# A change to a kernel

A Trainium2 kernel in raw Bass. Each change is traced through the code before it is run; then its result is given, and at the end why.

## The inputs

From the reference program:

~~~python
D_MODEL = 1024
BATCH = 1
SEQ = 1024
DEPTH = 1
CONV_WIDTH = D_MODEL
CONV_K = 3
N_Q_HEADS = 16
N_KV_HEADS = 4
HEAD_DIM = 64
ATTN_WIDTH = N_Q_HEADS * HEAD_DIM
KV_WIDTH = N_KV_HEADS * HEAD_DIM
WINDOW = 128
BLOCK = 128
N_BRANCHES = 2
EPS = 1e-6
NEG_INF = -1e30
IN_SIZES = (CONV_WIDTH, CONV_WIDTH, CONV_WIDTH, CONV_WIDTH,
            ATTN_WIDTH, KV_WIDTH, KV_WIDTH, ATTN_WIDTH,
            N_BRANCHES * D_MODEL)
IN_COLS = sum(IN_SIZES)
SPLIT_POINTS = tuple(int(c) for c in np.cumsum(IN_SIZES)[:-1])
N_MIXERS = 2
N_ATTN_LAYERS = (DEPTH + N_MIXERS - 1) // N_MIXERS
N_SSM_LAYERS = DEPTH // N_MIXERS
ATTN_HEAD_DIM = 64
ATTN_HEADS = D_MODEL // ATTN_HEAD_DIM
Q_BLOCK = 128
SSM_EXPAND = 2
SSM_D_INNER = SSM_EXPAND * D_MODEL
SSM_HEAD_DIM = 64
SSM_HEADS = SSM_D_INNER // SSM_HEAD_DIM
SSM_GROUPS = 8
SSM_STATE = 128
SSM_CONV = 4
SSM_CHUNK = 128
SSM_XBC = SSM_D_INNER + 2 * SSM_GROUPS * SSM_STATE
FFN_DIM = 2816
FFN_CONV = 3
PLE_DIM = 256
LN_EPS = 1e-5
def setup_inputs(seed=0):
    out = dict(first_inputs(seed))
    for name, value in second_inputs(seed + 1).items():
        if name != "x":
            out[name + "_2"] = value
    return out
def setup_inputs(seed=0):
    import zlib
    import numpy as np
    out = dict(_drawn_inputs(seed))
    spreads = {}
    factors = {'q_norm_g': 8.0,
     'k_norm_g': 8.0,
     'sinks': 200.0,
     'gate_b': 8.0,
     'ln_mix_b_2': 2.84,
     'ffn_conv_b_2': 8.0,
     'ln_ffn_b_2': 2.953,
     'ple_b_gate_2': 23.955}
    for name, (base, spread) in spreads.items():
        noise = np.random.default_rng([zlib.crc32(name.encode()), seed]).standard_normal(out[name].shape)
        drawn = base * np.exp(spread * noise) if base else spread * noise
        out[name] = __import__('jax').numpy.asarray(drawn.astype(out[name].dtype))
    for name, factor in factors.items():
        out[name] = (out[name] * factor).astype(out[name].dtype)
    return out
~~~

## The kernel

This version passes the check below. Parts that the changes do not touch are left out, as marked.

~~~python
from contextlib import ExitStack
import numpy as np
import concourse.bass as bass
import concourse.mybir as mybir
F32 = mybir.dt.float32
F32R = mybir.dt.float32r
ALU = mybir.AluOpType
ACT = mybir.ActivationFunctionType
AX = mybir.AxisListType.X
P = 128
D = 1024
S = 1024
KT = D // P
HALF = 512
# ... lines 15 to 18 left out
FT = FFN // P
NGRP = FT // 2
PLE_KT = 2
NEG = -1e30
SCALE = DH ** -0.5
ALPHA = 2.0 ** 0.25
# ... lines 25 to 28 left out
U_PAIR = U_SWA + 5
U_AOUT = U_PAIR + 3 * NPAIR - 1
U_OUT = U_AOUT + KT
# ... lines 32 to 42 stand in the diff
O_PLE = T_FFN + 4 * NGRP
O_GATE = O_PLE + KT
C_NORM = 0
C_CONV = C_NORM + KT
C_QG = C_CONV + 3 * KT
C_KG = C_QG + 1
C_GATEB = C_KG + 1
C_FCW = C_GATEB + 2 * KT
C_FCB = C_FCW + 3 * FT
C_LN1G = C_FCB + FT
C_LN1B = C_LN1G + KT
C_LN2G = C_LN1B + KT
C_LN2B = C_LN2G + KT
C_PLEB = C_LN2B + KT
C_BF = C_PLEB + KT
C_SINK = C_BF + 1
# ... lines 59 to 65 stand in the diff
        self.sq = sem(n + "_sq")
        self.sq_used = sem(n + "_sq_used")
        self.std = sem(n + "_std")
        self.rstd = sem(n + "_rstd")
        self.y = sem(n + "_y")
        self.yb = sem(n + "_yb")
        self.hi = sem(n + "_hi")
        self.lo = sem(n + "_lo")
# ... lines 74 to 94 left out
        self.hi = sem(n + "_hi")
        self.lo = sem(n + "_lo")
# ... lines 97 to 110 left out
def build(nc, xT, weights, cols, pT, out, t_scr, g_scr, c_scr):
    ctx = ExitStack()
    with ctx:
# ... lines 114 to 128 left out
        feat_mean = fixed("feat_mean", [P, P], F32)
        cst = fixed("cst", [P, N_COLS], F32)
        eps_rms = fixed("eps_rms", [P, 1], F32)
        eps_ln = fixed("eps_ln", [P, 1], F32)
# ... lines 133 to 139 left out
        a_hi = fixed("a_hi", [P, KT, S], F32R)
        a_lo_at = top[0]
        a_lo = fixed("a_lo", [P, KT, S], F32R)
        b_hi_at = top[0]
        b_hi = fixed("b_hi", [P, KT, S], F32R)
        b_lo_at = top[0]
        b_lo = fixed("b_lo", [P, KT, S], F32R)
        over_at = top[0]
        def overlay(at, *specs):
            top[0] = at
# ... lines 150 to 156 stand in the diff
        cv_v, cv_u, cv_y, cv_g, cv_o = overlay(over_at, ("cv_v", [P, S], F32), ("cv_u", [P, S + 2], F32),
                                               ("cv_y", [P, S], F32), ("cv_g", [P, S], F32), ("cv_o", [P, S], F32))
        mix_y, mix_g, mix_t = overlay(over_at, ("mix_y", [P, S], F32), ("mix_g", [P, S], F32), ("mix_t", [P, S], F32))
        def psum(name, n):
            return ctx.enter_context(nc.psum_tensor(name, [P, n], F32))
        bank = [psum(f"bank{h}", HALF) for h in range(2)]
        score = [psum(f"score{s}", S) for s in range(2)]
        flip = psum("flip", HALF)
        pv = psum("pv", HALF)
        down_bank = [[score[h][:, m * HALF:(m + 1) * HALF] for m in range(2)] for h in range(2)]
# ... lines 167 to 186 left out
        fq_hi0, fq_lo0, fk_hi0, fk_lo0, fq_hi1, fq_lo1, fk_hi1, fk_lo1 = overlay(
            a_lo_at, *((f"f{x}_{part}{t}", [P, S], F32R) for t in range(2) for x in ("q", "k") for part in ("hi", "lo")))
        f_hi, f_lo = ((fq_hi0, fk_hi0), (fq_hi1, fk_hi1)), ((fq_lo0, fk_lo0), (fq_lo1, fk_lo1))
        (f_o,) = overlay(a_hi_at, ("f_o", [P, KT, S], F32))
        fv, fp0, fp1, fp2, fp_hi, fp_lo, fc0, fc1, f_fold, f_raw = overlay(
            over_at, ("fv", [P, NB, 2, P], F32R), ("fp0", [P, S], F32), ("fp1", [P, S], F32),
# ... lines 193 to 200 stand in the diff
            ("g_sig", [P, S], F32), ("g_out", [P, S], F32))
        def sem(name):
            return ctx.enter_context(nc.semaphore(name))
        cols_in = sem("cols_in")
# ... lines 205 to 207 left out
        w_lo = sem("w_lo")
        tile_done = [sem(f"tile_done{h}") for h in range(2)]
        tile_out = [sem(f"tile_out{h}") for h in range(2)]
        n0, n1, n2 = NormSemaphores(sem, "n0"), NormSemaphores(sem, "n1"), NormSemaphores(sem, "n2")
        sw, fx = AttentionSemaphores(sem, "sw"), AttentionSemaphores(sem, "fx")
        conv_step = sem("conv_step")
        conv_o = sem("conv_o")
# ... lines 215 to 223 left out
        x_in = [sem(f"x_in_{s}") for s in range(2)]
# ... lines 225 to 229 left out
        z_part = sem("z_part")
        ffn_pad = sem("ffn_pad")
        up_conv = sem("up_conv")
        up_gelu = sem("up_gelu")
        up_prod = sem("up_prod")
        up_hi = sem("up_hi")
        up_lo = sem("up_lo")
        down_out = [sem(f"down_out{h}") for h in range(2)]
        z_alpha = sem("z_alpha")
        p_in = sem("p_in")
        ple_hi = sem("ple_hi")
        ple_lo = sem("ple_lo")
# ... lines 242 to 250 left out
        def hs(h):
            return slice(h * HALF, (h + 1) * HALF)
        def col(c):
            return cst[:, bass.ds(c, 1)] if not isinstance(c, int) else cst[:, c:c + 1]
        @block.sync
        def _(sp):
# ... lines 257 to 263 left out
        def _(pool):
# ... lines 265 to 279 left out
            pool.wait_ge(const_made, 10)
            nc.gpsimd.tensor_scalar(ident_r[:], ident[:], 1.0, 1.0, ALU.mult, ALU.mult).then_inc(const_made, 1)
            nc.gpsimd.tensor_scalar(mask_r[:], mask_f[:], 1.0, 1.0, ALU.mult, ALU.mult).then_inc(const_made, 1)
# ... lines 283 to 292 stand in the diff
                    src = raw[b][:].rearrange("p (k c) -> p k c", c=P)
# ... lines 294 to 338 stand in the diff
                    for h in range(2):
# ... lines 340 to 358 stand in the diff
            def flip_v(at, dst, src, h, ready):
                pe.wait_ge(tile_out[h], ready)
                for b in range(4):
                    last = nc.tensor.transpose(dst[:, b * P:(b + 1) * P],
                                               src[:, (4 * h + b) * P:(4 * h + b + 1) * P], ident[:])
                last.then_inc(at.v_flip, 1)
            def part(u, t, slot, h, k, hi, lo):
# ... lines 366 to 372 left out
                for j, (ws, a) in enumerate(((whi, hi), (whi, lo), (wlo, hi))):
                    last = nc.tensor.matmul(bank[0][:], ws[slot][:, k, :], a[:, k, hs(h)],
# ... lines 375 to 464 left out
            def forget_pair(it, pp, fills):
# ... lines 466 to 520 left out
                for s in range(NST):
# ... lines 522 to 524 left out
                    if fills and s < 15:
                        for i in range(8 * (s // 3) + (0, 3, 6)[s % 3], 8 * (s // 3) + (3, 6, 8)[s % 3]):
                            forget_part(it if pp == 0 else it + 1, 1 - pp, i)
# ... lines 528 to 536 stand in the diff
            with pe.Fori(0, KT) as j:
                for c, (hi, lo) in enumerate(((b_hi, b_lo), (a_hi, a_lo))):
                    tile(j * 2 + (U_MIX + c), j * 2 + (U_MIX + c), c, hi, lo)
            for c in range(5):
                u = U_SWA + c
                tile(u, u, u % 2, a_hi, a_lo)
# ... lines 543 to 566 left out
            tile(U_F, U_F, U_F % 2, b_hi, b_lo)
            for i in range(40):
                forget_part(0, 0, i)
            with pe.Fori(0, NPAIR // 2 - 1) as it:
                for pp in range(2):
                    forget_pair(it, pp, True)
            for pp in range(2):
# ... lines 574 to 584 stand in the diff
            def down(u, group, parity, seen):
# ... lines 586 to 632 stand in the diff
                    nc.scalar.activation(dst[:, hs(h)], bank[h][:], ACT.Copy).then_inc(tile_out[h], 1)
            def v_hi(at, v, src, h, n):
                act.wait_ge(at.v_flip, n + 1)
                nc.scalar.activation(v[:, 4 * h:4 * h + 4, :, 0:DH],
                                     src.rearrange("p (b h d) -> p b h d", h=2, d=DH), ACT.Copy).then_inc(at.v_hi, 1)
            def raw_and_square(src, t, n, h, raw, square):
                act.wait_ge(tile_done[h], t + 1)
# ... lines 640 to 653 left out
            def window_pair(it, pp):
# ... lines 655 to 659 left out
                def expo(s):
# ... lines 661 to 663 left out
                    for j in range(4):
                        cols = slice(j * 2 * P, (j + 1) * 2 * P)
                        one = slice(4 * (s % 2) + j, 4 * (s % 2) + j + 1)
                        nc.scalar.activation(sp[s % 2][:, cols], score[s % 2][:, cols], ACT.Exp, bias=neg_max[:, one],
                                             scale=SCALE, accum_out=row_sum[:, one]).then_inc(sw.exp, 1)
# ... lines 669 to 731 left out
            def forget_pair(it, pp, fills):
# ... lines 733 to 740 left out
                def normalise(s):
                    w = (STEPS[s][1] + 1) * P
                    act.wait_ge(fx.inv, st + (s + 1))
                    nc.scalar.activation(fp[s % 3][:, 0:w], fp[s % 3][:, 0:w], ACT.Copy,
                                         scale=row_inv[:, s % 4:s % 4 + 1]).then_inc(fx.prob, 1)
# ... lines 746 to 760 left out
                for s in range(NST):
# ... lines 762 to 769 left out
                    if s % 4 == 3:
                        act.wait_ge(fx.o, gr + s // 4)
                        act.wait_ge(fx.pv, it * 16 + (8 * pp + (s + 1) // 2))
                        nc.scalar.activation(f_fold[0:DH, :], pv[DH:P, :], ACT.Copy).then_inc(fx.fold, 1)
# ... lines 774 to 783 stand in the diff
                for h in range(2):
# ... lines 785 to 790 stand in the diff
                copy_tile(mix_y, j * 2 + U_MIX)
                for h in range(2):
                    act.wait_ge(tile_done[h], j * 2 + (U_MIX + 2))
                    settle()
                    nc.scalar.activation(mix_g[:, hs(h)], bank[h][:], ACT.Sigmoid,
                                         bias=col(j + C_GATEB)).then_inc(tile_out[h], 1)
# ... lines 797 to 863 left out
            for h in range(2):
                act.wait_ge(tile_done[h], U_F + 1)
                nc.scalar.activation(fp0[0:16, hs(h)], bank[h][0:16, :], ACT.Identity,
                                     bias=cst[0:16, C_BF:C_BF + 1]).then_inc(tile_out[h], 1)
# ... lines 868 to 881 left out
            with act.Fori(0, NPAIR // 2 - 1) as it:
                for pp in range(2):
                    forget_pair(it, pp, True)
            for pp in range(2):
                forget_pair(NPAIR // 2 - 1, pp, pp == 0)
# ... lines 887 to 910 stand in the diff
                    up(it * 24 + (T_FFN + 4 + 12 * g), it * 4 + (2 * g + 2), (g + 1) % 2)
            act.wait_ge(up_lo, 2 * FT)
            for k in range(PLE_KT):
                act.dma_start(p_raw[:, k, :], pT[k, :, :]).then_inc(p_in, 16)
# ... lines 915 to 923 stand in the diff
                        act.wait_ge(g_done, 2 * j - 1 + h)
                    act.wait_ge(tile_done[h], T_GATE + j + 1)
                    nc.scalar.activation(g_sig[:, hs(h)], bank[h][:], ACT.Sigmoid, bias=col(C_PLEB + j)).then_inc(tile_out[h], 1)
                act.wait_ge(g_sum, 2 * j + 2)
                act.dma_start(out[j, :, :], g_out[:]).then_inc(out_stored, 16)
            act.wait_ge(out_stored, 16 * KT)
        @block.vector
# ... lines 931 to 952 stand in the diff
                                dst[:, 4 * h:4 * h + 4, :, 0:DH].bitcast(F32), ALU.subtract).then_inc(at.v_lo, 1)
            def normed(n, gain, raw, square):
                dve.wait_ge(sw.q_rstd, n * 2 + 2)
                v.scalar_tensor_tensor(raw[:], raw[:], col(gain), square[:], ALU.mult, ALU.mult).then_inc(sw.q_n, 1)
            def normed_lo(n, hi, lo, raw):
                dve.wait_ge(sw.q_hi, n + 1)
                v.tensor_tensor(lo[:], raw[:], hi[:].bitcast(F32), ALU.subtract).then_inc(sw.q_lo, 1)
# ... lines 960 to 1023 left out
            def forget_pair(it, pp, fills):
                st, ch, gr = it * (2 * NST) + pp * NST, it * (2 * NCH) + pp * NCH, it * 8 + 4 * pp
                following = (it, 1) if pp == 0 else (it + 1, 0)
                def maxima(s):
# ... lines 1028 to 1035 left out
                    v.tensor_tensor_reduce(out=fp[s % 3][:, 0:w], in0=score[s % 2][:, 0:w], in1=fc[hh][:, 0:w],
                                           scale=SCALE, scalar=-3.0e38, op0=ALU.subtract, op1=ALU.max,
# ... lines 1038 to 1056 left out
                for s in range(NST):
# ... lines 1058 to 1065 left out
                    if s % 4 == 3:
                        hh, qb = STEPS[s]
                        dve.wait_ge(fx.fold, gr + (s // 4 + 1))
                        v.tensor_tensor(f_o[hh * DH:(hh + 1) * DH, it * 2 + pp, hs(qb // 4)], pv[0:DH, :],
# ... lines 1070 to 1077 stand in the diff
                    dve.wait_ge(tile_out[h], i * 4 + 1)
                    dve.wait_ge(tile_done[h], i * 4 + 2)
                    v.tensor_tensor(cv_u[:, 2 + h * HALF:2 + (h + 1) * HALF], bank[h][:], cv_v[:, hs(h)],
                                    ALU.mult).then_inc(tile_out[h], 1)
                for h in range(2):
                    dve.wait_ge(tile_out[h], i * 4 + 2)
                v.tensor_scalar(cv_y[:], cv_u[:, 0:S], col(i * 3 + C_CONV), None, ALU.mult).then_inc(conv_step, 1)
# ... lines 1085 to 1156 left out
            with dve.Fori(0, NPAIR // 2 - 1) as it:
# ... lines 1158 to 1160 left out
                forget_pair(NPAIR // 2 - 1, pp, pp == 0)
            for j in range(NPAIR):
                dve.wait_ge(fx.o_hi, j + 1)
# ... lines 1164 to 1183 stand in the diff
                    dve.wait_ge(tile_out[h], before + (2 * c + 2))
                v.tensor_scalar(up_y[:], up_g[:, 0:S], col(f * 3 + C_FCW), col(f + C_FCB), ALU.mult,
                                ALU.add).then_inc(up_conv, 1)
                for k in (1, 2):
                    dve.wait_ge(up_conv, f * 3 + k)
                    v.scalar_tensor_tensor(up_y[:], up_g[:, k:k + S], col(f * 3 + (C_FCW + k)), up_y[:], ALU.mult,
                                           ALU.add).then_inc(up_conv, 1)
            def gated(n, c, parity):
                f = n + c
                dve.wait_ge(up_gelu, f + 1)
                for h in range(2):
                    v.tensor_tensor(up_o[:, hs(h)], up_y[:, hs(h)], up_u[:, hs(h)], ALU.mult).then_inc(up_prod, 1)
                for h in range(2):
                    dve.wait_ge(up_hi, f * 2 + (h + 1))
                    v.tensor_tensor(a_lo[:, 2 * parity + c, hs(h)], up_o[:, hs(h)],
                                    a_hi[:, 2 * parity + c, hs(h)].bitcast(F32), ALU.subtract).then_inc(up_lo, 1)
            def down(t, m):
# ... lines 1201 to 1208 stand in the diff
            dve.wait_ge(z_alpha, KT)
            with dve.Fori(0, (NGRP - 1) // 2) as it:
                for g in range(2):
                    n = it * 4 + (2 * g + 2)
                    before = it * 8 + (T_FFN + 4 + 4 * g)
                    t = it * 24 + (T_FFN + 8 + 12 * g)
                    convolved(before, n, 0)
                    gated(n, 0, (g + 1) % 2)
                    convolved(before, n, 1)
                    for m in range(2):
                        down(t, m)
                    gated(n, 1, (g + 1) % 2)
# ... lines 1221 to 1239 stand in the diff
                for h in range(2):
                    dve.wait_ge(tile_out[h], O_GATE + j + 1)
                    v.tensor_tensor(g_out[:, hs(h)], ple[:, j, hs(h)], g_sig[:, hs(h)], ALU.mult).then_inc(g_done, 1)
                for h in range(2):
                    dve.wait_ge(g_done, 2 * j + h + 1)
                    v.tensor_tensor(g_out[:, hs(h)], g_out[:, hs(h)], z[:, j, hs(h)], ALU.add).then_inc(g_sum, 1)
def lay_out(a):
    a = {k: np.asarray(v) for k, v in a.items()}
    def units(w):
        n = w.shape[1] // P
        return w.reshape(KT, P, n, P).transpose(2, 1, 0, 3).reshape(n, P, KT * P)
# ... lines 1251 to 1261 left out
    seq = []
# ... lines 1263 to 1266 left out
    seq += [k[0], k[1], q[0], v[0], v[1]]
    for p in range(NPAIR):
        seq += ([q[p + 1]] if p + 1 < NPAIR else []) + [z_a[p], g_b[p]]
    seq += [*attn_out, *w_out]
    w2 = a["attn_w_in_2"][0]
    seq += [*units(np.pad(w2[:, 3 * D:], ((0, 0), (0, P - 2 * NPAIR))))]
# ... lines 1273 to 1279 stand in the diff
    for n in range(NGRP):
        seq += [u[2 * n], g[2 * n], u[2 * n + 1], g[2 * n + 1]]
        if n:
            seq += [*down[n - 1]]
    seq += [*down[-1], *quarters(a["ple_w_proj_2"][0]), *units(a["ple_w_gate_2"][0])]
    weights = np.stack(seq)
# ... lines 1286 to 1316 left out
~~~

## The check

Each version is built for the chip and then run in the instruction-level simulator with its race detector on. The run must end, and the outputs must be finite and agree with the reference within bounds. A version can fail by a data race, a semaphore race, a deadlock, NaN or inf, wrong values, a read of memory that it has not written, or a refusal by the build. The simulator fills memory that was never written with NaN and refuses most reads of bytes that still belong to an earlier tile.

## Change 1, to the kernel above

~~~diff
--- before.py
+++ after.py
@@ -32,11 +32,12 @@
 U_F = U_OUT + KT
 U_FOX = U_F + 1
 U_FOUT = U_FOX + 3 * NPAIR
-U_FFN = U_FOUT + KT
+U_FFN = U_FOUT + 2 * KT
 U_PLE = U_FFN + 6 * NGRP
 U_GATE = U_PLE + 2
 U_END = U_GATE + KT
-T_FFN = U_FFN
+T_FOUT = U_FOUT
+T_FFN = T_FOUT + KT
 T_PLE = T_FFN + 12 * NGRP
 T_GATE = T_PLE + KT
 T_END = T_GATE + KT
@@ -59,7 +60,7 @@
 N_COLS = C_SINK + 2 * NPAIR
 class NormSemaphores:
     def __init__(self, sem, n):
-        self.x_in = sem(n + "_x_in")
+        self.x_in = [sem(f"{n}_x_in{h}") for h in range(2)]
         self.acc = sem(n + "_acc")
         self.mean = sem(n + "_mean")
         self.centred = sem(n + "_centred")
@@ -150,7 +151,7 @@
             made = [fixed(*x) for x in specs]
             assert top[0] <= total, (top[0], total)
             return made
-        z, sq0, sq1, nrm, acc = overlay(over_at, ("z", [P, KT, S], F32), ("sq0", [P, S], F32), ("sq1", [P, S], F32),
+        z, sq0, sq1, nrm, acc = overlay(over_at, ("z", [P, KT, S], F32), ("sq0", [P, HALF], F32), ("sq1", [P, HALF], F32),
                                         ("nrm", [P, S], F32), ("acc", [P, S], F32))
         sq = [sq0, sq1]
         (mask_f,) = overlay(b_hi_at, ("mask_f", [P, 3 * P], F32))
@@ -193,8 +194,9 @@
             ("fp2", [P, S], F32), ("fp_hi", [P, NB, 2, P], F32R), ("fp_lo", [P, NB, 2, P], F32R), ("fc0", [P, S], F32), ("fc1", [P, S], F32),
             ("f_fold", [P, HALF], F32), ("f_raw", [P, S], F32))
         fp, fc = (fp0, fp1, fp2), (fc0, fc1)
-        _, up_u, up_g, up_y, up_o = overlay(over_at, ("z_again", [P, KT, S], F32), ("up_u", [P, S], F32),
-                                            ("up_g", [P, S + 2], F32), ("up_y", [P, S], F32), ("up_o", [P, S], F32))
+        *_, up_y, up_o, up_u, up_g = overlay(
+            over_at, ("z_again", [P, KT, S], F32), ("sq_again", [P, 2 * HALF], F32), ("up_y", [P, S], F32),
+            ("up_o", [P, S], F32), ("up_u", [P, S], F32), ("up_g", [P, S + 2], F32))
         (ple,) = overlay(b_hi_at, ("ple", [P, KT, S], F32))
         p_raw, p_hi, p_lo, g_sig, g_out = overlay(
             b_lo_at, ("p_raw", [P, PLE_KT, S], F32), ("p_hi", [P, PLE_KT, S], F32R), ("p_lo", [P, PLE_KT, S], F32R),
@@ -283,10 +285,10 @@
             nc.gpsimd.memset(eps_rms[:], RMS_EPS).then_inc(const_made, 1)
             nc.gpsimd.memset(eps_ln[:], LN_EPS).then_inc(const_made, 1)
             settle = settler(pool)
-            def split(u, slot, freed):
+            def split(u, slot, done, freed):
                 for b in range(2):
-                    if freed is not None and b == 0:
-                        pool.wait_ge(tile_done[1], freed)
+                    if done is not None and b == 0:
+                        pool.wait_ge(done, freed)
                     pool.wait_ge(raw_in[b], u * 16 + 16)
                     settle()
                     hi, lo = whi[slot][:, 4 * b:4 * b + 4, :], wlo[slot][:, 4 * b:4 * b + 4, :]
@@ -294,45 +296,46 @@
                     nc.gpsimd.tensor_scalar(hi, src, 1.0, 1.0, ALU.mult, ALU.mult).then_inc(w_hi, 1)
                     pool.wait_ge(w_hi, u * 2 + (b + 1))
                     nc.gpsimd.tensor_tensor(lo, src, hi.bitcast(F32), ALU.subtract).then_inc(w_lo, 1)
-            split(0, 0, None)
-            split(1, 1, None)
-            assert (U_FFN + 4 - 2) % 2 == 1
-            with pool.Fori(0, (U_FFN + 4 - 3) // 2) as it:
+            split(0, 0, None, 0)
+            split(1, 1, None, 0)
+            assert (U_FOUT + 2 - 2) % 2 == 1
+            with pool.Fori(0, (U_FOUT - 1) // 2) as it:
                 for c in range(2):
-                    split(it * 2 + (2 + c), c, it * 2 + (1 + c))
-            u = U_FFN + 3
-            split(u, u % 2, u - 1)
+                    split(it * 2 + (2 + c), c, tile_done[1], it * 2 + (1 + c))
+            u = U_FOUT + 1
+            split(u, u % 2, tile_done[1], u - 1)
+            with pool.Fori(0, KT) as it:
+                for c in range(2):
+                    u = U_FOUT + 2 + c
+                    split(it * 2 + u, u % 2, tile_done[c], it + (T_FOUT + 1))
+            for c in range(2):
+                u = U_FFN + 2 + c
+                split(u, u % 2, tile_done[1], T_FFN + 1 + c)
             freed = (-1, 0, 1, 2, 3, 4)
             with pool.Fori(0, NGRP - 1) as it:
                 for c in range(6):
-                    split(it * 6 + (U_FFN + 4 + c), (U_FFN + c) % 2, it * 12 + (T_FFN + 4 + freed[c]))
+                    split(it * 6 + (U_FFN + 4 + c), (U_FFN + c) % 2, tile_done[1], it * 12 + (T_FFN + 4 + freed[c]))
             t = T_FFN + 4 + 12 * (NGRP - 1)
             for c, freed in enumerate((t - 4, t, t + 4, t + 8)):
                 u = U_FFN + 4 + 6 * (NGRP - 1) + c
-                split(u, u % 2, freed)
+                split(u, u % 2, tile_done[1], freed)
             for c in range(KT):
                 u = U_GATE + c
-                split(u, u % 2, (T_PLE + 4, T_PLE + 8)[c] if c < 2 else T_GATE + c - 1)
+                split(u, u % 2, tile_done[1], (T_PLE + 4, T_PLE + 8)[c] if c < 2 else T_GATE + c - 1)
         @block.tensor
         def _(pe):
-            def product(psum_ap, w, hi, lo, kts, wk, h):
+            def product(psum_ap, w, hi, lo, kts, wk, h, first=True, final=True):
                 n = len(kts)
                 for i, (kt, k) in enumerate(zip(kts, wk)):
                     for j, (ws, a) in enumerate(((whi, hi), (whi, lo), (wlo, hi))):
                         last = nc.tensor.matmul(psum_ap, ws[w][:, k, :], a[:, kt, hs(h)],
-                                                start=(i == 0 and j == 0), stop=(i == n - 1 and j == 2))
+                                                start=(first and i == 0 and j == 0), stop=(final and i == n - 1 and j == 2))
                 return last
             def tile(u, before, slot, hi, lo):
                 pe.wait_ge(w_lo, u * 2 + 2)
                 for h in range(2):
                     pe.wait_ge(tile_out[h], before)
                     product(bank[h][:], slot, hi, lo, range(KT), range(KT), h).then_inc(tile_done[h], 1)
-            def quarter_tiles(u, before, slot, hi, lo, kts):
-                pe.wait_ge(w_lo, u * 2 + 2)
-                for m in range(4):
-                    for h in range(2):
-                        pe.wait_ge(tile_out[h], before + m)
-                        product(bank[h][:], slot, hi, lo, kts, (2 * m, 2 * m + 1), h).then_inc(tile_done[h], 1)
             def down_tiles(u, group, q, slot, kts):
                 pe.wait_ge(w_lo, u * 2 + 2)
                 for m in range(4 * q, 4 * q + 4):
@@ -340,19 +343,23 @@
                         pe.wait_ge(down_out[h], group * KT + max(m - 1, 0))
                         product(down_bank[h][m % 2], slot, a_hi, a_lo, kts, (2 * (m % 4), 2 * (m % 4) + 1),
                                 h).then_inc(tile_done[h], 1)
-            def norm(ns, mean):
-                if mean:
-                    for h in range(2):
-                        if h == 0:
-                            pe.wait_ge(ns.acc, 2 * KT)
-                        nc.tensor.matmul(score[0][:, hs(h)], feat_mean[:], acc[:, hs(h)],
-                                         start=True, stop=True).then_inc(ns.mean, 1)
-                for j in range(KT):
-                    pe.wait_ge(ns.sq, j + 1)
-                    for h in range(2):
-                        last = nc.tensor.matmul(score[1][:, hs(h)], feat_mean[:], sq[j % 2][:, hs(h)],
-                                                start=(j == 0), stop=(j == KT - 1))
-                    last.then_inc(ns.sq_used, 1)
+            def mean(ns, h):
+                pe.wait_ge(ns.acc, h * KT + KT)
+                nc.tensor.matmul(score[0][:, hs(h)], feat_mean[:], acc[:, hs(h)], start=True, stop=True).then_inc(ns.mean, 1)
+            def squares(ns, h, tiles):
+                for j in tiles:
+                    i = h * KT + j
+                    pe.wait_ge(ns.sq, i + 1)
+                    nc.tensor.matmul(score[1][:, hs(h)], feat_mean[:], sq[i % 2][:], start=(j == 0),
+                                     stop=(j == KT - 1)).then_inc(ns.sq_used, 1)
+            def half(u, before, slot, hi, lo, h, ready=None):
+                pe.wait_ge(w_lo, u * 2 + 2)
+                pe.wait_ge(tile_out[h], before)
+                for k in range(KT):
+                    if ready is not None:
+                        pe.wait_ge(ready, h * KT + k + 1)
+                    last = product(bank[h][:], slot, hi, lo, [k], [k], h, k == 0, k == KT - 1)
+                last.then_inc(tile_done[h], 1)
             def mean_square(n, h, dst, square):
                 pe.wait_ge(sw.q_sq, n * 2 + (h + 1))
                 nc.tensor.matmul(dst, head_mean[:], square[:, hs(h)], start=True, stop=True).then_inc(sw.q_ms, 1)
@@ -528,9 +535,14 @@
                     if s % 2:
                         values(s)
             pe.wait_ge(const_made, 14)
-            norm(n0, False)
-            pe.wait_ge(n0.lo, KT)
-            with pe.Fori(0, KT) as i:
+            for h in range(2):
+                squares(n0, h, range(KT))
+            for h in range(2):
+                for c in range(2):
+                    half(c, c, c, a_hi, a_lo, h, n0.lo)
+            for c in (2, 3):
+                tile(c, c, c % 2, a_hi, a_lo)
+            with pe.Fori(1, KT) as i:
                 for c in range(4):
                     tile(i * 4 + c, i * 4 + c, c % 2, a_hi, a_lo)
             pe.wait_ge(conv_lo, 2 * KT)
@@ -574,11 +586,20 @@
                 forget_pair(NPAIR // 2 - 1, pp, pp == 0)
             pe.wait_ge(tile_out[1], U_FOUT)
             pe.wait_ge(fx.o_lo, NPAIR)
-            with pe.Fori(0, KT // 2) as j:
+            def out_half(j, i, c, h):
+                pe.wait_ge(w_lo, (i + U_FOUT) * 2 + 2)
+                pe.wait_ge(tile_out[c], j + (T_FOUT + h * KT // 2))
+                product(bank[c][:], (U_FOUT + c) % 2, a_lo, a_hi, range(KT), range(KT), h).then_inc(tile_done[c], 1)
+            with pe.Fori(0, KT // 2) as it:
                 for c in range(2):
-                    tile(j * 2 + (U_FOUT + c), j * 2 + (U_FOUT + c), (U_FOUT + c) % 2, a_lo, a_hi)
-            norm(n1, True)
-            pe.wait_ge(n1.lo, KT)
+                    out_half(it, it * 2 + c, c, 0)
+            for j in range(KT):
+                out_half(j // 2, KT + j, j % 2, 1)
+                if j == 0:
+                    mean(n1, 0)
+                elif j <= 4:
+                    squares(n1, 0, (2 * j - 2, 2 * j - 1))
+            mean(n1, 1)
             def up(u, before):
                 for c in range(4):
                     tile(u + c, before + c, (U_FFN + c) % 2, b_hi, b_lo)
@@ -586,47 +607,80 @@
                 pe.wait_ge(up_lo, seen)
                 for q in range(2):
                     down_tiles(u + q, group, q, (U_FFN + q) % 2, (2 * parity, 2 * parity + 1))
-            up(U_FFN, T_FFN)
+            half(U_FFN, T_FFN, U_FFN % 2, b_hi, b_lo, 0, n1.lo)
+            squares(n1, 1, range(KT))
+            half(U_FFN + 1, T_FFN + 1, (U_FFN + 1) % 2, b_hi, b_lo, 0, n1.lo)
+            for c in range(2):
+                half(U_FFN + c, T_FFN + c, (U_FFN + c) % 2, b_hi, b_lo, 1, n1.lo)
+            for c in (2, 3):
+                tile(U_FFN + c, T_FFN + c, (U_FFN + c) % 2, b_hi, b_lo)
             with pe.Fori(0, (NGRP - 1) // 2) as it:
                 for g in range(2):
                     u = U_FFN + 4 + 6 * g
                     up(it * 12 + u, it * 8 + (T_FFN + 4 + 4 * g))
                     down(it * 12 + (u + 4), it * 2 + g, g, it * 8 + 4 * (g + 1))
-            down(U_PLE - 2, NGRP - 1, (NGRP - 1) % 2, 4 * NGRP)
+            pe.wait_ge(up_lo, 4 * NGRP)
+            pe.wait_ge(w_lo, U_PLE * 2)
+            kts = (2 * ((NGRP - 1) % 2), 2 * ((NGRP - 1) % 2) + 1)
+            for h in range(2):
+                for m in range(KT):
+                    pe.wait_ge(down_out[h], (NGRP - 1) * KT + max(m - 1, 0))
+                    product(down_bank[h][m % 2], (U_PLE - 2 + m // 4) % 2, a_hi, a_lo, kts, (2 * (m % 4), 2 * (m % 4) + 1),
+                            h).then_inc(tile_done[h], 1)
+                    if h == 1 and m == 1:
+                        mean(n2, 0)
             pe.wait_ge(ple_lo, PLE_KT)
-            for q in range(2):
-                quarter_tiles(U_PLE + q, O_PLE + 4 * q, (U_PLE + q) % 2, p_hi, p_lo, range(PLE_KT))
-            norm(n2, True)
-            pe.wait_ge(n2.lo, KT)
-            for j in range(KT):
+            def ple_tile(m):
+                u = U_PLE + m // 4
+                if m % 4 == 0:
+                    pe.wait_ge(w_lo, u * 2 + 2)
+                for h in range(2):
+                    pe.wait_ge(tile_out[h], O_PLE + m)
+                    product(bank[h][:], u % 2, p_hi, p_lo, range(PLE_KT), (2 * (m % 4), 2 * (m % 4) + 1),
+                            h).then_inc(tile_done[h], 1)
+            ple_tile(0)
+            mean(n2, 1)
+            ple_tile(1)
+            pe.wait_ge(down_out[1], NGRP * KT)
+            squares(n2, 0, range(KT))
+            ple_tile(2)
+            ple_tile(3)
+            squares(n2, 1, range(KT))
+            for m in range(4, KT):
+                ple_tile(m)
+            for h in range(2):
+                half(U_GATE, O_GATE, U_GATE % 2, a_hi, a_lo, h, n2.lo)
+            for j in range(1, KT):
                 tile(U_GATE + j, O_GATE + j, (U_GATE + j) % 2, a_hi, a_lo)
         @block.scalar
         def _(act):
             settle = settler(act)
             act.dma_start(cst[:], cols).then_inc(cols_in, 16)
-            for j in range(KT):
-                act.dma_start(z[:, j, :], xT[j, :, :]).then_inc(n0.x_in, 16)
-            def norm(ns, mean, hi, bias):
+            for h in range(2):
                 for j in range(KT):
-                    if mean:
-                        act.wait_ge(ns.centred, j + 1)
-                    elif j == 0:
-                        act.wait_ge(ns.x_in, 16 * KT)
-                    if j >= 2:
-                        act.wait_ge(ns.sq_used, j - 1)
-                    nc.scalar.activation(sq[j % 2][:], z[:, j, :], ACT.Square).then_inc(ns.sq, 1)
-                act.wait_ge(ns.sq_used, KT)
-                act.wait_ge(cols_in, 16)
+                    act.dma_start(z[:, j, hs(h)], xT[j, :, hs(h)]).then_inc(n0.x_in[h], 16)
+            def square(ns, h, j, mean):
+                i = h * KT + j
+                if mean:
+                    act.wait_ge(ns.centred, i + 1)
+                else:
+                    act.wait_ge(ns.x_in[h], 16 * KT)
+                if i >= 2:
+                    act.wait_ge(ns.sq_used, i - 1)
+                nc.scalar.activation(sq[i % 2][:], z[:, j, hs(h)], ACT.Square).then_inc(ns.sq, 1)
+            def root(ns, h, eps):
+                act.wait_ge(ns.sq_used, (h + 1) * KT)
                 act.wait_ge(const_made, 14)
-                nc.scalar.activation(nrm[:], score[1][:], ACT.Ln, bias=eps_ln[:] if mean else eps_rms[:]).then_inc(ns.std, 1)
-                act.wait_ge(ns.std, 1)
-                nc.scalar.activation(nrm[:], nrm[:], ACT.Exp, scale=-0.5).then_inc(ns.rstd, 1)
-                for j in range(KT):
-                    act.wait_ge(ns.y, j + 1)
-                    if bias is not None:
-                        nc.scalar.activation(z[:, j, :], z[:, j, :], ACT.Identity, bias=col(bias + j)).then_inc(ns.yb, 1)
-                        act.wait_ge(ns.yb, j + 1)
-                    nc.scalar.activation(hi[:, j, :], z[:, j, :], ACT.Copy).then_inc(ns.hi, 1)
+                nc.scalar.activation(nrm[:, hs(h)], score[1][:, hs(h)], ACT.Ln, bias=eps[:]).then_inc(ns.std, 1)
+                act.wait_ge(ns.std, h + 1)
+                nc.scalar.activation(nrm[:, hs(h)], nrm[:, hs(h)], ACT.Exp, scale=-0.5).then_inc(ns.rstd, 1)
+            def norm_hi(ns, h, j, hi, bias):
+                i = h * KT + j
+                act.wait_ge(ns.y, i + 1)
+                if bias is not None:
+                    nc.scalar.activation(z[:, j, hs(h)], z[:, j, hs(h)], ACT.Identity, bias=col(bias + j)).then_inc(ns.yb, 1)
+                    act.wait_ge(ns.yb, i + 1)
+                nc.scalar.activation(hi[:, j, hs(h)], z[:, j, hs(h)], ACT.Copy).then_inc(ns.hi, 1)
             def copy_tile(dst, t):
                 for h in range(2):
                     act.wait_ge(tile_done[h], t + 1)
@@ -774,10 +828,23 @@
                     if fills and s in (9, 15):
                         act.wait_ge(fx.max, st + (8 if s == 9 else 16))
                         sums_in(*following, s // 15)
-            norm(n0, False, a_hi, None)
-            with act.Fori(0, KT) as i:
-                act.wait_ge(conv_o, i * 2)
-                copy_tile(cv_v, i * 4)
+            for j in range(KT):
+                square(n0, 0, j, False)
+            root(n0, 0, eps_rms)
+            act.wait_ge(cols_in, 16)
+            for j in range(KT):
+                square(n0, 1, j, False)
+                norm_hi(n0, 0, j, a_hi, None)
+            root(n0, 1, eps_rms)
+            def copy_half(dst, t, h):
+                act.wait_ge(tile_done[h], t + 1)
+                nc.scalar.activation(dst[:, hs(h)], bank[h][:], ACT.Copy).then_inc(tile_out[h], 1)
+            act.wait_ge(n0.y, KT + 1)
+            copy_half(cv_v, 0, 0)
+            for j in range(KT):
+                norm_hi(n0, 1, j, a_hi, None)
+            copy_half(cv_v, 0, 1)
+            def conv_tile(i):
                 for h in range(2):
                     act.wait_ge(tile_done[h], i * 4 + 4)
                     nc.scalar.activation(cv_g[:, hs(h)], bank[h][:], ACT.Silu).then_inc(tile_out[h], 1)
@@ -785,6 +852,11 @@
                     act.wait_ge(conv_o, i * 2 + (h + 1))
                     settle()
                     nc.scalar.activation(b_hi[:, i, hs(h)], cv_o[:, hs(h)], ACT.Copy).then_inc(conv_hi, 1)
+            conv_tile(0)
+            with act.Fori(1, KT) as i:
+                act.wait_ge(conv_o, i * 2)
+                copy_tile(cv_v, i * 4)
+                conv_tile(i)
             act.wait_ge(conv_lo, 2 * KT)
             with act.Fori(0, KT) as j:
                 act.wait_ge(mix_done, j * 2)
@@ -887,24 +959,38 @@
             act.wait_ge(fx.o, 4 * NPAIR)
             for j in range(NPAIR):
                 nc.scalar.activation(a_lo[:, j, :], f_o[:, j, :], ACT.Copy).then_inc(fx.o_hi, 1)
-            norm(n1, True, b_hi, C_LN1B)
-            act.wait_ge(n1.lo, KT)
+            def gate_half(t, c, h):
+                act.wait_ge(tile_done[h], t + (2 * c + 2))
+                nc.scalar.activation(up_g[:, 2 + h * HALF:2 + (h + 1) * HALF], bank[h][:], ACT.Copy).then_inc(tile_out[h], 1)
+            for h in range(2):
+                for j in range(KT):
+                    square(n1, h, j, True)
+                if h == 1:
+                    act.wait_ge(n1.lo, KT)
+                    copy_half(up_u, T_FFN, 0)
+                root(n1, h, eps_ln)
+                if h == 1:
+                    act.wait_ge(ffn_pad, 1)
+                    gate_half(T_FFN, 0, 0)
+                for j in range(KT):
+                    norm_hi(n1, h, j, b_hi, C_LN1B)
+            copy_half(up_u, T_FFN, 1)
+            gate_half(T_FFN, 0, 1)
             for j in range(KT):
+                act.wait_ge(n1.lo, KT + j + 1)
                 nc.scalar.activation(z[:, j, :], z[:, j, :], ACT.Copy, scale=ALPHA).then_inc(z_alpha, 1)
             def up(t, n, parity):
                 for c in range(2):
-                    act.wait_ge(up_prod, (n + c) * 2)
-                    copy_tile(up_u, t + 2 * c)
-                    for h in range(2):
-                        act.wait_ge(tile_done[h], t + (2 * c + 2))
-                        nc.scalar.activation(up_g[:, 2 + h * HALF:2 + (h + 1) * HALF], bank[h][:],
-                                             ACT.Copy).then_inc(tile_out[h], 1)
+                    if not isinstance(n, int) or c:
+                        act.wait_ge(up_prod, (n + c) * 2)
+                        copy_tile(up_u, t + 2 * c)
+                        for h in range(2):
+                            gate_half(t, c, h)
                     act.wait_ge(up_conv, (n + c) * 3 + 3)
                     nc.scalar.activation(up_y[:], up_y[:], ACT.Gelu).then_inc(up_gelu, 1)
                     for h in range(2):
                         act.wait_ge(up_prod, (n + c) * 2 + (h + 1))
                         nc.scalar.activation(a_hi[:, 2 * parity + c, hs(h)], up_o[:, hs(h)], ACT.Copy).then_inc(up_hi, 1)
-            act.wait_ge(ffn_pad, 1)
             up(T_FFN, 0, 0)
             with act.Fori(0, (NGRP - 1) // 2) as it:
                 for g in range(2):
@@ -915,9 +1001,25 @@
             act.wait_ge(p_in, 16 * PLE_KT)
             for k in range(PLE_KT):
                 nc.scalar.activation(p_hi[:, k, :], p_raw[:, k, :], ACT.Copy).then_inc(ple_hi, 1)
-            for m in range(KT):
+            for j in range(KT):
+                square(n2, 0, j, True)
+                if j == 1:
+                    for m in range(2):
+                        copy_tile(ple[:, m, :], T_PLE + m)
+            root(n2, 0, eps_ln)
+            for j in range(2):
+                square(n2, 1, j, True)
+            for j in range(KT):
+                norm_hi(n2, 0, j, a_hi, C_LN2B)
+                if j in (3, 5):
+                    copy_tile(ple[:, (j + 1) // 2, :], T_PLE + (j + 1) // 2)
+            for j in range(2, KT):
+                square(n2, 1, j, True)
+            root(n2, 1, eps_ln)
+            for m in range(4, KT):
                 copy_tile(ple[:, m, :], T_PLE + m)
-            norm(n2, True, a_hi, C_LN2B)
+                for j in (2 * m - 8, 2 * m - 7):
+                    norm_hi(n2, 1, j, a_hi, C_LN2B)
             for j in range(KT):
                 for h in range(2):
                     if j:
@@ -931,22 +1033,24 @@
         def _(dve):
             v = nc.vector
             settle = settler(dve)
-            def norm(ns, mean, hi, lo, gain):
-                if mean:
-                    dve.wait_ge(ns.mean, 2)
-                    for j in range(KT):
-                        v.tensor_tensor(z[:, j, :], z[:, j, :], score[0][:], ALU.subtract).then_inc(ns.centred, 1)
-                dve.wait_ge(ns.rstd, 1)
-                def scaled(j):
-                    if mean:
-                        dve.wait_ge(ns.sq, j + 1)
-                    v.scalar_tensor_tensor(z[:, j, :], z[:, j, :], col(gain + j), nrm[:], ALU.mult, ALU.mult).then_inc(ns.y, 1)
-                scaled(0)
-                for j in range(KT):
+            def centre(ns, h, j):
+                dve.wait_ge(ns.mean, h + 1)
+                v.tensor_tensor(z[:, j, hs(h)], z[:, j, hs(h)], score[0][:, hs(h)], ALU.subtract).then_inc(ns.centred, 1)
+            def scaled(ns, h, j, gain):
+                dve.wait_ge(ns.rstd, h + 1)
+                dve.wait_ge(ns.sq, h * KT + j + 1)
+                v.scalar_tensor_tensor(z[:, j, hs(h)], z[:, j, hs(h)], col(gain + j), nrm[:, hs(h)], ALU.mult,
+                                       ALU.mult).then_inc(ns.y, 1)
+            def norm_lo(ns, h, j, hi, lo):
+                dve.wait_ge(ns.hi, h * KT + j + 1)
+                v.tensor_tensor(lo[:, j, hs(h)], z[:, j, hs(h)], hi[:, j, hs(h)].bitcast(F32), ALU.subtract).then_inc(ns.lo, 1)
+            def scaled_and_lo(ns, h, hi, lo, gain, tiles):
+                for j in tiles:
+                    if j == 0:
+                        scaled(ns, h, 0, gain)
                     if j + 1 < KT:
-                        scaled(j + 1)
-                    dve.wait_ge(ns.hi, j + 1)
-                    v.tensor_tensor(lo[:, j, :], z[:, j, :], hi[:, j, :].bitcast(F32), ALU.subtract).then_inc(ns.lo, 1)
+                        scaled(ns, h, j + 1, gain)
+                    norm_lo(ns, h, j, hi, lo)
             def v_lo(at, dst, src, h, n):
                 dve.wait_ge(at.v_hi, n + 1)
                 v.tensor_tensor(dst[:, 4 * h:4 * h + 4, :, DH:P], src.rearrange("p (b h d) -> p b h d", h=2, d=DH),
@@ -1070,8 +1174,9 @@
                                         f_fold[0:DH, :], ALU.add).then_inc(fx.o, 1)
             dve.wait_ge(cols_in, 16)
             v.tensor_scalar(neg_sink[:], cst[:, C_SINK:C_SINK + 2 * NPAIR], -1.0, None, ALU.mult).then_inc(conv_step, 1)
-            norm(n0, False, a_hi, a_lo, C_NORM)
-            dve.wait_ge(n0.lo, KT)
+            for h in range(2):
+                scaled_and_lo(n0, h, a_hi, a_lo, C_NORM, range(KT))
+            dve.wait_ge(n0.lo, 2 * KT)
             v.memset(cv_u[:, 0:2], 0.0).then_inc(conv_step, 1)
             with dve.Fori(0, KT) as i:
                 for h in range(2):
@@ -1164,20 +1269,31 @@
                 v.tensor_tensor(a_hi[:, j, :], f_o[:, j, :], a_lo[:, j, :].bitcast(F32), ALU.subtract).then_inc(fx.o_lo, 1)
             dve.wait_ge(fx.o_lo, NPAIR)
             v.memset(acc[:], 0.0).then_inc(z_part, 1)
-            with dve.Fori(0, KT) as j:
-                for h in range(2):
-                    dve.wait_ge(tile_done[h], j + (U_FOUT + 1))
-                    v.scalar_tensor_tensor(z[:, j, hs(h)], b_hi[:, j, hs(h)].bitcast(F32), ALPHA, bank[h][:], ALU.mult,
-                                           ALU.add).then_inc(tile_out[h], 1)
-                for h in range(2):
-                    dve.wait_ge(tile_out[h], j + (U_FOUT + 1))
-                    v.scalar_tensor_tensor(z[:, j, hs(h)], b_lo[:, j, hs(h)].bitcast(F32), ALPHA, z[:, j, hs(h)], ALU.mult,
-                                           ALU.add).then_inc(z_part, 1)
-                for h in range(2):
-                    dve.wait_ge(z_part, j * 2 + (h + 2))
-                    v.tensor_tensor(acc[:, hs(h)], acc[:, hs(h)], z[:, j, hs(h)], ALU.add).then_inc(n1.acc, 1)
-                dve.wait_ge(n1.acc, j * 2 + 2)
-            norm(n1, True, b_hi, b_lo, C_LN1G)
+            v.memset(up_g[:, 0:2], 0.0).then_inc(ffn_pad, 1)
+            def out_half(j, i, c, h, summed):
+                done = T_FOUT + h * KT // 2 + 1
+                dve.wait_ge(tile_done[c], i + done)
+                v.scalar_tensor_tensor(z[:, j, hs(h)], b_hi[:, j, hs(h)].bitcast(F32), ALPHA, bank[c][:], ALU.mult,
+                                       ALU.add).then_inc(tile_out[c], 1)
+                dve.wait_ge(tile_out[c], i + done)
+                v.scalar_tensor_tensor(z[:, j, hs(h)], b_lo[:, j, hs(h)].bitcast(F32), ALPHA, z[:, j, hs(h)], ALU.mult,
+                                       ALU.add).then_inc(z_part, 1)
+                dve.wait_ge(z_part, summed + 2)
+                dve.wait_ge(n1.acc, summed)
+                v.tensor_tensor(acc[:, hs(h)], acc[:, hs(h)], z[:, j, hs(h)], ALU.add).then_inc(n1.acc, 1)
+            with dve.Fori(0, KT // 2) as it:
+                for c in range(2):
+                    out_half(it * 2 + c, it, c, 0, it * 2 + c)
+            for j in range(KT):
+                out_half(j, j // 2, j % 2, 1, KT + j)
+                if j < 4:
+                    for k in (2 * j, 2 * j + 1):
+                        centre(n1, 0, k)
+                else:
+                    scaled_and_lo(n1, 0, b_hi, b_lo, C_LN1G, (2 * j - 8, 2 * j - 7))
+            for j in range(KT):
+                centre(n1, 1, j)
+            scaled_and_lo(n1, 1, b_hi, b_lo, C_LN1G, range(KT))
             def convolved(before, n, c):
                 f = n + c
                 for h in range(2):
@@ -1201,8 +1317,6 @@
                 for h in range(2):
                     dve.wait_ge(tile_done[h], t + (m + 1))
                     v.tensor_tensor(z[:, m, hs(h)], z[:, m, hs(h)], down_bank[h][m % 2], ALU.add).then_inc(down_out[h], 1)
-            dve.wait_ge(n1.lo, KT)
-            v.memset(up_g[:, 0:2], 0.0).then_inc(ffn_pad, 1)
             for c in range(2):
                 convolved(T_FFN, 0, c)
                 gated(0, c, 0)
@@ -1221,19 +1335,26 @@
                     for m in range(2, KT):
                         down(t, m)
             dve.wait_ge(up_lo, 2 * FT)
-            for m in range(KT):
-                down(T_PLE - KT, m)
-                for h in range(2):
+            for h in range(2):
+                for m in range(KT):
+                    dve.wait_ge(tile_done[h], T_PLE - KT + m + 1)
+                    v.tensor_tensor(z[:, m, hs(h)], z[:, m, hs(h)], down_bank[h][m % 2], ALU.add).then_inc(down_out[h], 1)
                     dve.wait_ge(down_out[h], (NGRP - 1) * KT + m + 1)
                     if m:
-                        dve.wait_ge(n2.acc, 2 * m)
+                        dve.wait_ge(n2.acc, h * KT + m)
                         v.tensor_tensor(acc[:, hs(h)], acc[:, hs(h)], z[:, m, hs(h)], ALU.add).then_inc(n2.acc, 1)
                     else:
                         v.tensor_copy(acc[:, hs(h)], z[:, m, hs(h)]).then_inc(n2.acc, 1)
-            for k in range(PLE_KT):
-                dve.wait_ge(ple_hi, k + 1)
-                v.tensor_tensor(p_lo[:, k, :], p_raw[:, k, :], p_hi[:, k, :].bitcast(F32), ALU.subtract).then_inc(ple_lo, 1)
-            norm(n2, True, a_hi, a_lo, C_LN2G)
+                if h == 0:
+                    for k in range(PLE_KT):
+                        dve.wait_ge(ple_hi, k + 1)
+                        v.tensor_tensor(p_lo[:, k, :], p_raw[:, k, :], p_hi[:, k, :].bitcast(F32),
+                                        ALU.subtract).then_inc(ple_lo, 1)
+            for h in range(2):
+                for j in range(KT):
+                    centre(n2, h, j)
+            for h in range(2):
+                scaled_and_lo(n2, h, a_hi, a_lo, C_LN2G, range(KT))
             for j in range(KT):
                 if j:
                     dve.wait_ge(out_stored, 16 * j)
@@ -1273,7 +1394,7 @@
     fq, fk, fv = (units(w2[:, i * D:(i + 1) * D]) for i in range(3))
     for p in range(NPAIR):
         seq += [fq[p], fk[p], fv[p]]
-    seq += [*units(a["attn_w_out_2"][0])]
+    seq += [*units(a["attn_w_out_2"][0])] * 2
     w_up, w_down = a["ffn_w_up_2"][0], a["ffn_w_down_2"][0]
     u, g = units(w_up[:, :FFN]), units(w_up[:, FFN:])
     down = [quarters(w_down[n * 2 * P:(n + 1) * 2 * P]) for n in range(NGRP)]
~~~

### Trace

1. The diff, hunk by hunk.
- Constants: `U_FFN = U_FOUT + 2 * KT`, new `T_FOUT`, `T_FFN = T_FOUT + KT`.
- `x_in` becomes two semaphores. `sq0`/`sq1` shrink to HALF. The FFN overlay is reordered.
- Pool `split` takes a semaphore, with new ranges of `u`.
- PE: `mean`, `squares`, `half`, `out_half` and `ple_tile` replace `norm`, `quarter_tiles` and some `tile` calls. The last down runs h-major.
- ACT and DVE: norms by halves, and the first conv and first FFN tiles by halves.
- `lay_out` stacks the `attn_w_out_2` units twice.

2. Layout from `over_at`, per partition.
- New norm layout: z 0–32K, sq0/sq1 32–36K, nrm 36–40K, acc 40–44K.
- FFN: up_y 36–40K (on nrm), up_o 40–44K (on acc), up_u 44–48K, up_g 48K to 52K+8.
- The end is 53256 bytes. The forget overlay ends at 50K and the old FFN overlay at 48K+32.
- Does `assert top[0] <= total` hold? Four 32K operands are 128K, and the small constants, some of them left out, about 4.5K. `whi`/`wlo` (two slots of 4K each) would be 16K and `raw` 4K, but their declarations and others are left out. That gives about 204.5K against roughly 208K usable. The total cannot be formed, so a small risk stays.

3. Weight order. The old assert makes U_FOUT odd, since `U_FFN + 2` was odd with U_FFN = U_FOUT + 8; the new assert agrees.
- The first loop covers u = 2..U_FOUT, then U_FOUT+1 frees on `u - 1`.
- The KT loop loads U_FOUT+2+2it+c, reusing the slot of out-half i = 2it+c. That product is number it+1 on bank c, since i = 8 (j = 0, h = 1) signals T_FOUT+5 and it = 4. `tile_done[c], it + (T_FOUT + 1)` fits through it = 7, u = U_FFN+1.
- U_FFN+2+c waits `tile_done[1]` at T_FFN+1+c, raised by the h = 1 half, which PE issues after the h = 0 half; matmuls complete in program order.
- The last down signals h1 m3 as t+4 and h1 m7 as t+8, after every h0 product. Slots for U_PLE and U_PLE+1 are therefore free. `lay_out` supplies the 16 units.

4. n0. ACT squares h0, and `sq_used, i - 1` guards both half buffers.
- `root` h0 reads one bank of score[1] while PE fills the other; each half is 2 KiB, a full bank.
- `scaled` waits rstd and sq, so z is not overwritten before its square.
- ACT then alternates `square(n0, 1, j)` and `norm_hi(n0, 0, j)`. i = 8 needs sq_used 7, and i = 15 needs 14; PE supplies these without waiting on n0.y.

5. `cv_v` lies on z[:,0,:]. Does `copy_half(cv_v, 0, 0)` destroy z[0,h0] too early?
- It needs tile_done[0] = 1, whose `half` waited n0.lo up to 8, so every h0 subtraction is over. h1 is in other bytes.
- The h1 copy needs n0.lo = 16 in the same way.
- PE's `half(1, 1, ..., 0)` needs tile_out[0] = 1. ACT gives it after y = 9, which needs only root 1. No cycle.
- DVE writes cv_u after `n0.lo, 2 * KT`. The loops from 1 continue counts 4, 8, and so on.

6. Out projection.
- h0: bank c takes products T_FOUT+1..+4. h1 takes +5..+8. DVE uses `T_FOUT + h * KT // 2 + 1`, which matches.
- z_part is 1 after the memset, so z addition number `summed` makes summed+2, as awaited. n1.acc is awaited at summed before each read-modify-write.
- PE j = 0 computes `mean(n1, 0)`, needing acc 8. DVE j = 0..3 centre 0..7. PE j = 1..4 consume those squares in pairs.
- DVE j = 4 needs tile_done[0] = T_FOUT+7, issued before PE's last square pair, and then rstd 1. ACT's root follows sq_used 8. No cycle.
- b_hi and b_lo h0 are rewritten while h1 is read: disjoint columns.

7. Moved pad: `v.memset(up_g[:, 0:2], 0.0)` now runs before n1. It touches 48K, inside f_raw (46–50K). Does f_raw still have a reader? The memset follows fx.o_lo, reached after all attention output. The last f_raw lines are left out, but ACT's `fx.o, 4 * NPAIR` and the conversions stand behind it. ACT waits `ffn_pad` before its gate copy, and DVE reads after tile_out.

8. n1 into FFN.
- PE: `half(U_FFN)` h0 waits lo 1..8, finished in DVE j = 7. Then squares h1, then `half(U_FFN+1)` h0 needing tile_out[0] = T_FFN+1.
- ACT: squares h1, `copy_half` (T_FFN+1), root, `gate_half` (T_FFN+2), then norm_hi h1. PE's h1 halves then find lo 9..16, and the next h1 half finds tile_out[1] = T_FFN+1 after norm_hi. No cycle.
- up_u and up_g miss z, sq, nrm and acc, so these early copies are safe.
- up_y overwrites nrm only after DVE's own last `scaled` was followed by hi and lo waits. up_o overwrites acc after mean 2.
- `up(T_FFN, 0, 0)` skips the c = 0 copies already made; inside Fori, n is an expression and both run.

9. Last down and n2. PE h0 m = 0..7, then h1.
- At h1 m1, `mean(n2, 0)` writes down_bank[0][0]. It waits acc 8, so m6 and m7 were read.
- DVE's p_lo between the halves needs only ACT's ple_hi. `mean(n2, 1)` waits acc 16 and writes down_bank[0][1], then free.
- Squares write score[1] after `down_out[1], NGRP * KT`.

10. Interleave of ple and n2.
- ACT copies ple 0 and 1 after square j = 1. PE's ple_tile(1) needs copy 0, and mean(n2, 1) needs only DVE.
- PE then eats squares h0, ple 2, and ple 3 after copy 2, which follows norm_hi j = 3. Copy 3 follows j = 5.
- Squares 8 and 9 were issued early with sq_used 7 and 8. PE finishes h1 squares while ACT issues 10..15.
- ACT copies 4..7 with two norm_hi each, and y ≥ 9 needs rstd 2. No cycle.
- a_hi is rewritten only after rstd, which follows all final down products. The gate halves wait lo per k and tile_out at O_GATE.

11. Accumulation groups: `half` starts only at k == 0, and no other group enters that bank meanwhile. Split square groups sit in score[1], a different bank from `out_half`.

12. No failure was found. The riskiest new access is ACT writing cv_v over z[0,h0] while n0 is still running; PE's `pe.wait_ge(ready, h * KT + k + 1)` before tile_done closes it. The residual doubts are the unprinted SBUF total and name reuse in left-out lines. The forecast is a pass.

Verdict before the run: it passes the check (chance of passing: 80 in 100).

### Result

The version passed the check.

## Why change 1 passed

A near version failed with a data race:

~~~text
RaceCondition: Single-core race (core 0)
WRITE(up_u_137) without proper synchronization with prior op READ(sq0_74) which is PE instruction #9341, but this WRITE is only synchronized with PE instructions through #9340.
Prior Instruction I-5860 :  PE Matmult wait:S[n1_sq]>=15 out=[dt.float32@score1_set+512:[[1024, 128], [1, 512]]] in=[dt.float32@sq0_74_set:[[512, 128], [1, 512]], dt.float32@feat_mean_59_set:[[128, 128], [1, 128]]] start_tensor_calc=False stop_tensor_calc=False tile_size=(128, 128) tile_position=(0, 0)  update:S[n1_sq_used]++1
[cut]
~~~

From that version to this one:

~~~diff
--- before.py
+++ after.py
@@ -195,6 +195,7 @@
             ("f_fold", [P, HALF], F32), ("f_raw", [P, S], F32))
         fp, fc = (fp0, fp1, fp2), (fc0, fc1)
-        _, up_u, up_g, up_y, up_o = overlay(over_at, ("z_again", [P, KT, S], F32), ("up_u", [P, S], F32),
-                                            ("up_g", [P, S + 2], F32), ("up_y", [P, S], F32), ("up_o", [P, S], F32))
+        *_, up_y, up_o, up_u, up_g = overlay(
+            over_at, ("z_again", [P, KT, S], F32), ("sq_again", [P, 2 * HALF], F32), ("up_y", [P, S], F32),
+            ("up_o", [P, S], F32), ("up_u", [P, S], F32), ("up_g", [P, S + 2], F32))
         (ple,) = overlay(b_hi_at, ("ple", [P, KT, S], F32))
         p_raw, p_hi, p_lo, g_sig, g_out = overlay(
@@ -1003,13 +1004,16 @@
             for j in range(KT):
                 square(n2, 0, j, True)
-            for m in range(2):
-                copy_tile(ple[:, m, :], T_PLE + m)
-            for j in range(KT):
+                if j == 1:
+                    for m in range(2):
+                        copy_tile(ple[:, m, :], T_PLE + m)
+            root(n2, 0, eps_ln)
+            for j in range(2):
                 square(n2, 1, j, True)
-            root(n2, 0, eps_ln)
-            for m in range(2, 4):
-                copy_tile(ple[:, m, :], T_PLE + m)
             for j in range(KT):
                 norm_hi(n2, 0, j, a_hi, C_LN2B)
+                if j in (3, 5):
+                    copy_tile(ple[:, (j + 1) // 2, :], T_PLE + (j + 1) // 2)
+            for j in range(2, KT):
+                square(n2, 1, j, True)
             root(n2, 1, eps_ln)
             for m in range(4, KT):
@@ -1266,4 +1270,5 @@
             dve.wait_ge(fx.o_lo, NPAIR)
             v.memset(acc[:], 0.0).then_inc(z_part, 1)
+            v.memset(up_g[:, 0:2], 0.0).then_inc(ffn_pad, 1)
             def out_half(j, i, c, h, summed):
                 done = T_FOUT + h * KT // 2 + 1
@@ -1313,5 +1318,4 @@
                     dve.wait_ge(tile_done[h], t + (m + 1))
                     v.tensor_tensor(z[:, m, hs(h)], z[:, m, hs(h)], down_bank[h][m % 2], ALU.add).then_inc(down_out[h], 1)
-            v.memset(up_g[:, 0:2], 0.0).then_inc(ffn_pad, 1)
             for c in range(2):
                 convolved(T_FFN, 0, c)
~~~

The riskiest spot is `copy_half(up_u, T_FFN, 0)` on ACT. It runs before `root(n1, 1, eps_ln)`, the first ACT wait for `sq_used` 16, so the last squares of the second half may still be unread.

The near version placed `up_u` right after z, at 32–36K, on sq0/sq1. Its first half is sq0. ACT's last square, i = 15, waited only for `sq_used` 14, the matmul of i = 13. The message names the next matmul, waiting `n1_sq` 15: i = 14, reading sq0. ACT was ordered only through #9340.

Here `*_, up_y, up_o, up_u, up_g` with `sq_again` puts `up_u` at 44–48K and `up_g` from 48K, clear of sq, nrm and acc. The deciding rule, from the message: a write needs a wait covering every earlier read of those bytes by another engine.

Further repairs are shown by the code, not run in the near version. Its `ffn_pad` memset followed DVE's n1 norm, while ACT waited for it before `norm_hi(n1, 1, ...)`: a cycle. Its ple copies 0 and 1 followed all first-half n2 squares, while PE needs copy 0 before `squares(n2, 0, ...)`, and ACT's third square needs `sq_used` 1: another cycle.

On a chip. No chip run of this version is shown, and a pass in the simulator leaves that open.

The trace in hindsight. The forecast was right. Step 8 decided it: "`up_u` and `up_g` miss z, sq, nrm and acc", from step 2's offsets, recounted as 32–36K for sq, 44–48K for `up_u` and 53256 bytes at the end. Step 10's interleave recounts too: squares 8 and 9 need `sq_used` 7 and 8, and copy 2 follows j = 3. Step 12 named `cv_v` over z as the riskiest write; the near version broke at `up_u`. Step 2's total rested on left-out declarations, and step 7's last reader of `f_raw` on left-out lines; the result settles both for the build and simulator only.

To carry over. When a norm is split into halves so that another engine's copies start before it ends, compare the byte ranges of the early destinations with every scratch buffer still being read, and find the wait that covers the last read. Check also that each pad or copy that an early consumer awaits is issued before its producer blocks on that consumer.
